# A change to a kernel

A Trainium2 kernel in raw Bass. Each change is traced through the code before it is run; then its result is given, and at the end why.

## The inputs

From the reference program:

~~~python
D_MODEL = 1024
BATCH = 1
SEQ = 512
DEPTH = 1
N_META = 16
BLOCK_Q = 128
EPS = 1e-6
NEG_INF = -1e30
SSM_WIDTH = D_MODEL // 2
SSM_GROUP = 16
SSM_GROUPS = SSM_WIDTH // SSM_GROUP
SSM_STATE = 64
DT_MIN = 1e-3
DT_MAX = 1e-1
ATT_HEADS = 4
QK_DIM = 64
V_DIM = 2 * QK_DIM
ATT_WIDTH = ATT_HEADS * V_DIM
QK_COLS = ATT_HEADS * 2 * QK_DIM
IN_COLS = SSM_WIDTH + 2 * QK_COLS + ATT_WIDTH + 2 * D_MODEL
SPLITS = (SSM_WIDTH,
          SSM_WIDTH + QK_COLS,
          SSM_WIDTH + 2 * QK_COLS,
          SSM_WIDTH + 2 * QK_COLS + ATT_WIDTH,
          SSM_WIDTH + 2 * QK_COLS + ATT_WIDTH + D_MODEL)
D_FF = ((8 * D_MODEL // 3 + 127) // 128) * 128
CONV_W = 3
DEPTH_2 = 2
GLA_HEADS = 4
GLA_DK = D_MODEL // 2 // GLA_HEADS
GLA_DV = D_MODEL // GLA_HEADS
GLA_GATE_RANK = 16
GLA_TAU = 16.0
GLA_CHUNK = 64
NSA_HEADS = 16
NSA_GROUPS = 4
NSA_HPG = NSA_HEADS // NSA_GROUPS
NSA_HEAD_DIM = D_MODEL // NSA_HEADS
CMP_BLOCK = 32
CMP_STRIDE = 16
CMP_HIDDEN = 256
SLC_BLOCK = 64
def setup_inputs(seed=0):
    out = dict(first_inputs(seed))
    for name, value in second_inputs(seed + 1).items():
        if name != "x":
            out[name + "_2"] = value
    return out
def setup_inputs(seed=0):
    import zlib
    import numpy as np
    out = dict(_drawn_inputs(seed))
    spreads = {}
    factors = {'ssm_a_re': 200.0,
     'ssm_glu_b': 8.0,
     'conv_b': 3.193,
     'gla_norm_g_2': 3.464,
     'nsa_cmp_pe_2': 3.792,
     'ssm_a_im': 10.739,
     'ssm_log_dt': 2.73,
     'ssm_b_re': 11.721,
     'ssm_b_im': 19.061,
     'ssm_c_re': 11.363,
     'ssm_c_im': 14.065}
    for name, (base, spread) in spreads.items():
        noise = np.random.default_rng([zlib.crc32(name.encode()), seed]).standard_normal(out[name].shape)
        drawn = base * np.exp(spread * noise) if base else spread * noise
        out[name] = __import__('jax').numpy.asarray(drawn.astype(out[name].dtype))
    for name, factor in factors.items():
        out[name] = (out[name] * factor).astype(out[name].dtype)
    return out
~~~

## The kernel

This version passes the check below. Parts that the changes do not touch are left out, as marked.

~~~python
from contextlib import ExitStack, contextmanager
import itertools
import math
import numpy as np
import concourse.bass as bass
from concourse import mybir
F32 = mybir.dt.float32
I32 = mybir.dt.int32
U32 = mybir.dt.uint32
F32R = mybir.dt.float32r
ALU = mybir.AluOpType
ACT = mybir.ActivationFunctionType
AX = mybir.AxisListType
P = 128
D = 1024
KD = D // P
# ... lines 17 to 19 left out
HALF = T1 // 2
TT = SEQ // P
EPS = 1e-6
LN_EPS = 1e-5
# ... lines 24 to 31 left out
GH = 4
NH = 16
NG = 4
NCMP = 31
NE = 16
# ... lines 37 to 43 left out
SPLITS = 5
# ... lines 45 to 98 left out
        at, out = 0, {}
# ... lines 100 to 108 left out
        self.eng, self.sem, self.n = eng, sem, 0
# ... lines 110 to 133 left out
    def send(self, sp):
        while self.sent < len(self.parts) and (self.sent < RING or self.sent - RING in self.free):
            n = self.sent
            if n == self.held:
                break
            if n >= RING and self.free[n - RING]:
                sp.wait_ge(*self.free[n - RING])
            for view, src in self.parts[n]:
                sp.dma_start(view(self.slot(n)), src() if callable(src) else src).then_inc(self.landed[n % RING], 16)
            self.sent += 1
    def arrived(self, pe, n):
        pe.wait_ge(self.landed[n % RING], self.target[n])
class Split:
    def __init__(self, W, nc, ws, slabs, sizes, hi_done, lo_done, read_by):
        self.W, self.nc, self.ws, self.slabs, self.sizes = W, nc, ws, slabs, sizes
        self.hi_done, self.lo_done, self.read_by, self.slots = hi_done, lo_done, read_by, ws.shape[1]
    def part(self, q, y):
        return self.ws[:, q % self.slots, y, 0:self.sizes[q]].bitcast(F32R)
    def hi(self, act, q):
        self.W.arrived(act, self.slabs[q])
        if q >= self.slots:
            act.wait_ge(*self.read_by[q - self.slots])
        self.nc.scalar.copy(self.part(q, 0), self.W.slot(self.slabs[q])[:, 0:self.sizes[q]]).then_inc(self.hi_done, 1)
    def lo(self, dve, q):
        dve.wait_ge(self.hi_done, q + 1)
        self.nc.vector.tensor_tensor(self.part(q, 1), self.W.slot(self.slabs[q])[:, 0:self.sizes[q]],
                                     self.ws[:, q % self.slots, 0, 0:self.sizes[q]], ALU.subtract).then_inc(self.lo_done, 1)
        self.W.retired_by(self.slabs[q], self.lo_done, q + 1)
    def both(self, pe, q, view):
        pe.wait_ge(self.lo_done, q + 1)
        return [view(self.part(q, y)) for y in range(2)]
# ... lines 165 to 179 left out
class Program:
    def __init__(self, nc, A, places1, places2, root):
        self.nc, self.A, self.p1, self.p2, self.root, self.stage_sems = nc, A, places1, places2, root, []
        self.ps = root.enter_context(nc.psum_tensor("ps", [P, 8, 512], F32))
        self.ring = self.sb(root, "ring", [P, RING, 2048])
        self.ident = self.sb(root, "ident", [P, P])
# ... lines 186 to 190 left out
        self.s5_y = nc.dram_tensor("s5_y", (4, P, C8, NB8), F32).ap()
# ... lines 192 to 198 stand in the diff
        self.W.held = self.n_moe[0][NGRP * EG][0]
# ... lines 200 to 207 left out
        self.W.free = {n: None for n in self.W.free}
    def sem(self, name):
        s = self.nc.alloc_semaphore(name=name)
        self.stage_sems.append(s)
        return s
    def sems(self, tag, *names):
        return [self.sem(f"{tag}_{x}") for x in names]
    def sb(self, ctx, name, shape, dt=F32):
        return ctx.enter_context(self.nc.sbuf_tensor(name, shape, dt))
    def const(self, which, name):
        a, b = (self.p1 if which == 1 else self.p2)[name]
        return self.A[f"const{which}"][:, a:b]
    def fm_slabs(self, w, c0, n, width=256):
        k = w.shape[0] // P
        return [self.W.add((slab_view(k, width), w[:, c0 + i * width:c0 + (i + 1) * width]
                            .rearrange("(k p) w -> p k w", p=P))) for i in range(n)]
    def tm_slabs(self, w, c0=0):
# ... lines 225 to 231 left out
        for it in range(len(units) + 2):
# ... lines 233 to 250 left out
    def weight_order(self):
# ... lines 252 to 266 left out
        self.n_gr = self.fm_slabs(w, 2064, 4)
# ... lines 268 to 275 stand in the diff
        self.n_no = self.tm_slabs(A["nsa_w_out_2"][0])
# ... lines 277 to 279 left out
        for bank, a, b in spans:
# ... lines 281 to 309 left out
    def tm_product(self, pe, slabs, lhsT, done, before=0, bank_free=None):
# ... lines 311 to 362 left out
    def norm_stage(self, tag, tiles, src, dst, dstT, kind, gam, bet, eps, loads=(), to_dram=None, dstT_lo=None):
        nc, ps, W = self.nc, self.ps, self.W
        with self.new_stage() as ctx:
# ... lines 366 to 368 left out
            st = self.lst if kind == "summed" else self.sb(ctx, tag + "_st", [P, 5, 8])
            epsb = self.lneps if kind == "summed" else self.sb(ctx, tag + "_eps", [P, 1])
            loaded, epsset, centred, rs, normed, turned, evac, lo_out, dve_own, act_own = self.sems(
                tag, "loaded", "epsset", "centred", "rs", "normed", "turned", "evac", "lo_out", "dve_own", "act_own")
            read = evac if dstT_lo is None else lo_out
# ... lines 374 to 376 left out
            @block.scalar
# ... lines 378 to 391 stand in the diff
                        link(nc.scalar.activation(junk[0:r], src[0:r, t, :], ACT.Square, **off,
                                                  accum_out=st[0:r, 0, t:t + 1]))
                    link(nc.scalar.activation(st[:, 1, 0:n], st[:, 0, 0:n], ACT.Ln, bias=epsb[:], scale=1 / D))
                    nc.scalar.activation(st[:, 2, 0:n], st[:, 1, 0:n], ACT.Exp, scale=-0.5).then_inc(rs, 1)
# ... lines 396 to 403 left out
            def _(dve):
# ... lines 405 to 425 left out
                    dve.wait_ge(centred, n)
# ... lines 427 to 434 stand in the diff
                        if i >= 2:
                            dve.wait_ge(turned, 2 * (i - 1))
# ... lines 437 to 444 stand in the diff
                        lo_part(i - 1)
# ... lines 446 to 471 left out
    def residual(self, link, t, new, centred, scale=ALPHA):
        st, y = self.lst, self.h[:, t, :].rearrange("p (a c) -> p a c", a=2)
        link(self.nc.vector.scalar_tensor_tensor(y, y, scale, new, ALU.mult, ALU.add, accum_out=st[:, 3, t:t + 1]))
        self.nc.vector.tensor_scalar(st[:, 4, t:t + 1], st[:, 3, t:t + 1], -1 / D, None, ALU.mult).then_inc(centred, 1)
    def squares(self, act, junk, centred):
        for t in range(TT):
            act.wait_ge(centred, t + 1)
            if t:
# ... lines 480 to 485 stand in the diff
            sb = self.sb
            ident = self.ident
# ... lines 488 to 555 left out
            KT = [(META, 0)] + [(P, META + P * t) for t in range(TT)]
# ... lines 557 to 1049 left out
    def attend_stage(self, m):
        nc, ps, W = self.nc, self.ps, self.W
        units = [(hd, i) for hd in range(H1) for i in range(TT + 1)]
        shape = [(META, META, 0)] + [(P, META + P * i, META + P * (i - 1)) for i in range(1, TT + 1)]
        KT = [(META, 0)] + [(P, META + P * t) for t in range(TT)]
# ... lines 1055 to 1224 left out
    def mix_stage(self, m):
        nc, ps, W, A, h = self.nc, self.ps, self.W, self.A, self.h
        with self.new_stage() as ctx:
# ... lines 1228 to 1243 left out
            KT = [(P, META + P * t, t) for t in range(TT)] + [(META, 0, TT)]
# ... lines 1245 to 1410 left out
        nc, ps, W, A, h = self.nc, self.ps, self.W, self.A, self.h
# ... lines 1412 to 1500 left out
        nc, ps, W, h = self.nc, self.ps, self.W, self.h
# ... lines 1502 to 1520 left out
        A, sb = self.A, self.sb
# ... lines 1522 to 1560 left out
    def gla_project(self, m):
        nc, ps, W, A, h = self.nc, self.ps, self.W, self.A, self.h
        with self.new_stage() as ctx:
# ... lines 1564 to 1793 left out
            def _(dve):
# ... lines 1795 to 1838 left out
                for it in range(N + 6):
# ... lines 1840 to 1873 left out
                    if hd is not None:
                        for a in range(2):
                            dve.wait_ge(oh_done, 2 * hd + a + 1)
# ... lines 1877 to 1886 stand in the diff
                    pool.dma_start(to, frm).then_inc(loaded, 16)
                pool.wait_ge(st_done, 2 * N)
                for to, frm in m["ln_loads"]:
                    pool.dma_start(to, frm).then_inc(self.ln_in, 16)
# ... lines 1891 to 1903 left out
    def moe_stage(self, tag, units, next_held, xT, yb, first, ln_loads):
        nc, ps, W, A, h = self.nc, self.ps, self.W, self.A, self.h
        with self.new_stage() as ctx:
# ... lines 1907 to 1971 left out
            def _(pe):
                for t in range(TT + 2):
                    if t < TT:
                        pe.wait_ge(normed, t + 1)
                        for k in range(KD):
# ... lines 1977 to 1979 left out
                            ins = nc.tensor.transpose(ps[:, b, P * (k % 4):P * (k % 4) + P], h[:, t, k * P:(k + 1) * P], self.ident[:])
                            if k % 4 == 3:
# ... lines 1982 to 1988 stand in the diff
# ... lines 1989 to 1996 left out
                    if u >= 0:
                        pe.wait_ge(part_out, u + 1)
# ... lines 1999 to 2019 stand in the diff
# ... lines 2020 to 2100 left out
            def _(act):
# ... lines 2102 to 2111 stand in the diff
                    W.arrived(act, slabs[q])
# ... lines 2113 to 2232 left out
            def _(dve):
# ... lines 2234 to 2259 left out
                def lo_x(blk, q):
# ... lines 2261 to 2274 stand in the diff
                    dve.wait_ge(rh_done, t + 1)
                    V.tensor_tensor(rl[:, t].bitcast(F32R).rearrange("p (k q) -> p k q", k=KD), h[:, t, :].rearrange("p (q k) -> p k q", k=KD),
                                    rh[:, t].rearrange("p (k q) -> p k q", k=KD), ALU.subtract).then_inc(rl_done, 1)
                rest_x(0)
                rest_x(1)
# ... lines 2280 to 2286 stand in the diff
                link(V.tensor_tensor(high[:], two[:, :, :, 0], two[:, :, :, 1], ALU.max))
# ... lines 2288 to 2292 left out
                link(V.reduce_max(gm[:, 1], by4(eq, TT), AX.X))
# ... lines 2294 to 2301 stand in the diff
                                     thr.rearrange("p (g a k) -> p g a k", g=NGRP, a=NGRP), ALU.is_gt))
                link(V.reduce_sum(extra[:], above[:].rearrange("p (g x) -> p g x", g=NGRP), AX.X))
# ... lines 2304 to 2309 left out
                link(V.reduce_sum(slotf[:], by4(over, TT), AX.X))
# ... lines 2311 to 2316 stand in the diff
                link(V.tensor_tensor(w[:], sel[:], s[:], ALU.mult))
                link(V.tensor_tensor(by4(w), by4(w), gsel[:, 0:16].unsqueeze(2).broadcast_to([P, 16, 4]), ALU.mult))
# ... lines 2319 to 2388 left out
                for t in range(TT):
                    V.scalar_tensor_tensor(h[:, t, :], h[:, t, :], ALPHA, rows[:, t, 0:D], ALU.mult, ALU.add).then_inc(h_out, 1)
                V.memset(lst[:], 0.0).then_inc(h_out, 1)
                dve.wait_ge(h_out, TT + 2)
                rest_y(1)
# ... lines 2394 to 2399 stand in the diff
                    sp.dma_start(to, frm).then_inc(loaded, 16)
# ... lines 2401 to 2406 left out
        A, sb = self.A, self.sb
# ... lines 2408 to 2436 left out
    def nsa(self, xT, gb, next_loads):
        sb = self.sb
        m = {"xT": xT, "gb": gb, "ln_loads": next_loads}
        with ExitStack() as at:
            m.update({"qT": sb(at, "nqT", [P, KD, SEQ]), "kd": sb(at, "nkd", [P, 2, NG, SEQ]),
                      "vsw": sb(at, "nvsw", [P, TT, 512]), "gates": sb(at, "ngates", [P, TT, 48]),
                      "kcT": sb(at, "nkcT", [P, NG, NCMP])})
            flat = xT[:].rearrange("p k c -> p (k c)")
            m["kpair"] = [[flat[:, 1024 * (2 * kv + 1 - q):] for q in range(2)] for kv in range(2)]
            with ExitStack() as cc:
                m.update({"o": sb(cc, "no_o", [P, TT, D]), "xh": sb(cc, "nxh", [P, KD, SEQ]), "xl": sb(cc, "nxl", [P, KD, SEQ])})
                self.norm_stage("l1", TILES2, self.h, self.h, m["xh"], "summed", gb[:, 0], gb[:, 1], LN_EPS, dstT_lo=m["xl"])
# ... lines 2449 to 2454 stand in the diff
    def nsa_project(self, m):
        nc, ps, W, A = self.nc, self.ps, self.W, self.A
        with self.new_stage() as ctx:
# ... lines 2458 to 2466 left out
            loaded, pr_done, raw_out, sw_done, rope_done, kc_out, dup, paired, own, cosd, g_done, g_out, g_turned, v_done, v_out, hi_done, lo_done = \
                self.sems("np", "loaded", "pr_done", "raw_out", "sw_done", "rope_done", "kc_out", "dup", "paired", "own", "cos_done",
                          "g_done", "g_out", "g_turned", "v_done", "v_out", "hi_done", "lo_done")
            loads = [(cos, self.const(2, "cos")), (sin, self.const(2, "sin")), (swap[:], self.const(2, "swap"))]
            loads += [(pe_[64 * g:64 * g + 64, :], A["nsa_cmp_pe_2"].rearrange("o t d -> d (o t)")) for g in range(2)]
# ... lines 2472 to 2481 stand in the diff
            def _(pe):
                for it in range(NT + 1):
                    if it < NT:
                        kind, n, i, what = tiles[it]
# ... lines 2486 to 2494 left out
                    if u >= 0 and tiles[u][0] == "rope":
# ... lines 2496 to 2577 left out
                        V.tensor_tensor(m["qT"][:, what[1], :], t2[:, 0], t2[:, 1], ALU.add).then_inc(rope_done, 1)
# ... lines 2579 to 2588 left out
            def _(pool):
                for to, frm in loads:
# ... lines 2591 to 2597 stand in the diff
                        for gp in range(2):
                            for e in range(2):
                                for u in range(2):
# ... lines 2601 to 2609 stand in the diff
                sp.wait_ge(dup, 16 * 8)
                sp.wait_ge(paired, 16 * 32)
    def nsa_compress(self, m):
        nc, ps, W, A = self.nc, self.ps, self.W, self.A
        with self.new_stage() as ctx:
# ... lines 2615 to 2624 left out
            swap = sb(ctx, "cm_swap", [P, P])
# ... lines 2626 to 2631 stand in the diff
                     (cs[:, 0:NCMP], self.const(2, "coscmp")), (cs[:, NCMP:2 * NCMP], self.const(2, "sincmp")),
# ... lines 2633 to 2672 left out
            @block.scalar
# ... lines 2674 to 2679 stand in the diff
                nc.scalar.copy(h1[:].rearrange("p k (g n) -> p (k g) n", g=NG),
                               ps[:, 2, 0:256].rearrange("p (k n) -> p k n", n=32)[:, :, 0:NCMP]).then_inc(h1_out, 1)
# ... lines 2682 to 2692 left out
            def _(pool):
                nc.gpsimd.memset(h1v[:], 0.0).then_inc(zeroed, 1)
                nc.gpsimd.memset(m["vc"][:], 0.0).then_inc(zeroed, 1)
            @block.vector
# ... lines 2697 to 2702 stand in the diff
# ... lines 2703 to 2716 left out
                link(V.tensor_tensor(m["kcT"][:], by4(ps[:, 6, 0:C4]), table(1), ALU.mult))
                link(V.tensor_tensor(m["kcT"][:], m["kcT"][:], t1[:], ALU.add))
# ... lines 2719 to 2721 left out
    def nsa_attention(self, m):
        nc, ps, W = self.nc, self.ps, self.W
        with self.new_stage() as ctx:
            sb = self.sb
            qT, kd, vsw, gates, vc, pcT, kcT = m["qT"], m["kd"], m["vsw"], m["gates"], m["vc"], m["pcT"], m["kcT"]
# ... lines 2727 to 2748 stand in the diff
            self.n_ln += 1
            block = ctx.enter_context(nc.Block())
            def banks_free(pe):
                def free(t):
# ... lines 2753 to 2755 left out
                    elif t == 2:
                        pe.wait_ge(t_out, 2 * N)
                    elif t == 3:
                        pe.wait_ge(lo_out, KD)
# ... lines 2760 to 2778 stand in the diff
                        i = units[n][2]
                        for e in range(2):
                            pe.wait_ge(scaled, 2 * n + e + 1)
                            if n:
                                pe.wait_ge(t_out, 2 * n + e - 1)
# ... lines 2784 to 2795 stand in the diff
                        u, j, i = units[n]
                        bank = 6 + u % 2
                        if n % PAIR == 0 and u >= 2:
                            pe.wait_ge(lo_out, u - 1)
                        pe.wait_ge(t_out, 2 * n + 2)
                        c = 256 * j + 64 * (u // 2)
                        for b in range(i + 1):
                            for e in range(2):
# ... lines 2804 to 2837 stand in the diff
                        nk = P * (units[n][2] + 1)
                        if n >= 2:
# ... lines 2840 to 2846 stand in the diff
                        act.wait_ge(maxed, it + 1)
# ... lines 2848 to 2864 stand in the diff
# ... lines 2865 to 2870 left out
# ... lines 2871 to 2888 stand in the diff
                    if 0 <= n < N:
                        u, j, i = units[n]
                        q, nk = st[:, n % 4], P * (i + 1)
                        dve.wait_ge(exped, 2 * n + 2)
                        link(V.reciprocal(q[:, 4:6], q[:, 2:4]))
                        link(V.tensor_tensor(q[:, 6:8], q[:, 4:6],
                                             gates[:, i, 6 * u:6 * u + 6].rearrange("p (e c) -> p c e", c=3)[:, 1 + j], ALU.mult))
# ... lines 2896 to 2928 stand in the diff
# ... lines 2929 to 2931 left out
# ... lines 2932 to 2937 stand in the diff
                    nc.gpsimd.memset(pc[i], 0.0).then_inc(c_zeroed, 1)
                pool.wait_ge(pv_done, N)
# ... lines 2940 to 2975 left out
~~~

## The check

Each version is built for the chip and then run in the instruction-level simulator with its race detector on. The run must end, and the outputs must be finite and agree with the reference within bounds. A version can fail by a data race, a semaphore race, a deadlock, NaN or inf, wrong values, a read of memory that it has not written, or a refusal by the build. The simulator fills memory that was never written with NaN and refuses most reads of bytes that still belong to an earlier tile.

## Change 1, to the kernel above

~~~diff
--- before.py
+++ after.py
@@ -192,7 +192,7 @@
         self.y_slots = nc.dram_tensor("y_slots", (NB * P, D), F32).ap()
         self.W = Weights(self.ring, self.sems("slab_landed", *range(RING)), self.sem("slab_used"))
         self.out_stored = self.sem("out_stored")
-        self.ln_in, self.squared, self.n_ln = self.sem("ln_in"), self.sem("ln_squared"), 0
+        self.ln_in, self.squared, self.rooted, self.n_ln = self.sem("ln_in"), self.sem("ln_squared"), self.sem("ln_rooted"), 0
         self.stage_sems = []
         self.group = [None] * NX
         self.weight_order()
@@ -268,8 +268,8 @@
         self.n_go = self.tm_slabs(A["gla_w_out_2"][0])
         self.n_moe = [self.moe_slabs(0)]
         w = A["nsa_w_in_2"][0]
+        self.n_nkv = [self.fm_slabs(w, c, 1)[0] for c in (1024, 1280, 1536, 2048)]
         self.n_nq = self.fm_slabs(w, 0, 4)
-        self.n_nkv = [self.fm_slabs(w, c, 1)[0] for c in (1024, 1280, 1536, 2048)]
         self.n_gate = self.fm_slabs(w, 2560, 1, 48)[0]
         self.n_nv = [self.fm_slabs(w, c, 1)[0] for c in (1792, 2304)]
         self.n_cmp = [self.cmp_slabs(A["nsa_w_cmp_k1_2"][0]), self.cmp_slabs(A["nsa_w_cmp_v1_2"][0])]
@@ -378,14 +378,12 @@
             def _(act):
                 for to, frm in loads:
                     act.dma_start(to, frm).then_inc(loaded, 16)
-                if kind == "summed":
-                    act.wait_ge(self.squared, TT * self.n_ln)
-                elif kind:
+                if kind in ("rms", "ln"):
                     act.preload_act_table_set("natural_log_exp_and_others")
                     act.wait_ge(epsset, 2)
-                if kind:
+                if kind in ("rms", "ln"):
                     link = Chain(act, act_own)
-                    for i, (r, t, c0) in enumerate(tiles if kind != "summed" else ()):
+                    for i, (r, t, c0) in enumerate(tiles):
                         if kind == "ln":
                             act.wait_ge(centred, i + 1)
                         off = {"bias": st[0:r, 4, t:t + 1]} if kind == "ln" else {}
@@ -427,8 +425,9 @@
                 if loads:
                     dve.wait_ge(loaded, 16 * len(loads))
                 if kind == "summed":
-                    dve.wait_ge(self.ln_in, 32 * self.n_ln)
-                dve.wait_ge(rs, 1)
+                    dve.wait_ge(self.rooted, 2 * self.n_ln)
+                else:
+                    dve.wait_ge(rs, 1)
                 for i, (r, t, c0) in enumerate(tiles):
                     x = src[0:r, t, :]
                     if kind == "rms":
@@ -437,8 +436,9 @@
                         nc.vector.scalar_tensor_tensor(y[0:r, i % 2, :], x, st[0:r, 2, t:t + 1], gam[0:r, :],
                                                        ALU.mult, ALU.mult).then_inc(normed, 1)
                     else:
-                        link(nc.vector.scalar_tensor_tensor(dst[0:r, t, :], x, st[0:r, 4, t:t + 1], gam[0:r, :],
-                                                            ALU.add, ALU.mult))
+                        if kind == "ln" or t >= 2:
+                            link(nc.vector.scalar_tensor_tensor(dst[0:r, t, :], x, st[0:r, 4, t:t + 1], gam[0:r, :],
+                                                                ALU.add, ALU.mult))
                         nc.vector.scalar_tensor_tensor(dst[0:r, t, :], dst[0:r, t, :], st[0:r, 2, t:t + 1], bet[0:r, :],
                                                        ALU.mult, ALU.add).then_inc(normed, 1)
                     if dstT_lo is not None and i:
@@ -480,6 +480,18 @@
                 act.wait_ge(self.squared, TT * (self.n_ln - 1) + t)
             self.nc.scalar.activation(junk, self.h[:, t, :], ACT.Square, bias=self.lst[:, 4, t:t + 1],
                                       accum_out=self.lst[:, 0, t:t + 1]).then_inc(self.squared, 1)
+        act.wait_ge(self.squared, TT * self.n_ln)
+        self.nc.scalar.activation(self.lst[:, 1], self.lst[:, 0], ACT.Ln, bias=self.lneps[:], scale=1 / D).then_inc(self.rooted, 1)
+        act.wait_ge(self.rooted, 2 * self.n_ln - 1)
+        self.nc.scalar.activation(self.lst[:, 2], self.lst[:, 1], ACT.Exp, scale=-0.5).then_inc(self.rooted, 1)
+    def centre(self, dve, link, gam, t):
+        x = self.h[:, t, :]
+        link(self.nc.vector.scalar_tensor_tensor(x, x, self.lst[:, 4, t:t + 1], gam, ALU.add, ALU.mult))
+    def centre_first(self, dve, link, gam):
+        dve.wait_ge(self.ln_in, 32 * self.n_ln)
+        for t in range(2):
+            dve.wait_ge(self.squared, TT * (self.n_ln - 1) + t + 1)
+            self.centre(dve, link, gam, t)
     def front_stage(self, m):
         nc, ps, W, A, h = self.nc, self.ps, self.W, self.A, self.h
         with self.new_stage() as ctx:
@@ -1877,10 +1889,12 @@
                             V.tensor_tensor(ol[:, 2 * hd + a].bitcast(F32R), oT[:, 2 * hd + a], oh[:, GH * a + hd], ALU.subtract).then_inc(ol_done, 1)
                 for q in range(15, 17):
                     S.lo(dve, q)
+                link(V.memset(self.lneps[:], LN_EPS))
                 link(V.memset(self.lst[:], 0.0))
                 for t in range(TT):
                     dve.wait_ge(y_done, t + 1)
                     self.residual(link, t, ps[:, ybank[t]:ybank[t] + 2, :], centred)
+                self.centre_first(dve, link, m["gb"][:, 0])
             @block.gpsimd
             def _(pool):
                 for to, frm in loads:
@@ -1982,7 +1996,7 @@
                                 ins.then_inc(turned, 1)
                     if t == 1:
                         pe.wait_ge(loaded, 16 * len(loads))
-                        pe.wait_ge(ones_set, 4)
+                        pe.wait_ge(ones_set, 3)
                     u = t - 1
                     if 0 <= u < TT:
                         pe.wait_ge(evac, 2 * u + 2)
@@ -1999,21 +2013,28 @@
                         ins = nc.tensor.matmul(ps[:, 4, NE * u:NE * (u + 1)], part4[:, u % 2], pick, start=True, stop=True)
                 ins.then_inc(lg_done, 1)
                 pe.wait_ge(g_done, 1)
-                pe.wait_ge(ones_set, 2)
+                pe.wait_ge(ones_set, 1)
                 nc.tensor.matmul(ps[:, 5, 0:20], before, gsel[:], start=True, stop=False)
                 for d in range(1, TT + 1):
                     ins = nc.tensor.matmul(ps[:, 5, 4 * d:20], ones[:], gsel[:, 0:20 - 4 * d], start=False, stop=(d == TT))
                 ins.then_inc(cum_done, 1)
+                def gathered(k, a):
+                    for t in range(TT):
+                        ins = nc.tensor.matmul(ps[:, xbank[k], 256 * a:256 * a + 256], (rh, rl)[a][:, t, k * P:(k + 1) * P].bitcast(F32R),
+                                               onehot[:, t].bitcast(F32R), start=(t == 0), stop=(t == TT - 1))
+                    if a:
+                        ins.then_inc(xp_done, 1)
+                pe.wait_ge(rh_done, TT)
+                pe.wait_ge(hot, TT)
+                for k in range(6):
+                    gathered(k, 0)
                 pe.wait_ge(rl_done, TT)
-                pe.wait_ge(hot, TT)
-                for k in range(KD):
-                    if k >= 6:
-                        pe.wait_ge(xp_out, k - 3)
+                for k in range(6):
+                    gathered(k, 1)
+                for k in range(6, KD):
+                    pe.wait_ge(xp_out, k - 3)
                     for a in range(2):
-                        for t in range(TT):
-                            ins = nc.tensor.matmul(ps[:, xbank[k], 256 * a:256 * a + 256], (rh, rl)[a][:, t, k * P:(k + 1) * P].bitcast(F32R),
-                                                   onehot[:, t].bitcast(F32R), start=(t == 0), stop=(t == TT - 1))
-                    ins.then_inc(xp_done, 1)
+                        gathered(k, a)
                 def turn_x(blk, q):
                     if q == 0:
                         pe.wait_ge(x_in[blk % 2], 32 * (blk // 2))
@@ -2102,10 +2123,6 @@
                 link = Chain(act, aown)
                 if first:
                     act.wait_ge(self.zeros_in, 16 * NB)
-                act.wait_ge(ones_set, 1)
-                act.wait_ge(squared, TT * n_ln)
-                link(nc.scalar.activation(lst[:, 1], lst[:, 0], ACT.Ln, bias=self.lneps[:], scale=1 / D))
-                nc.scalar.activation(lst[:, 2], lst[:, 1], ACT.Exp, scale=-0.5).then_inc(rs, 1)
                 def hi(q):
                     if q >= NQ:
                         return
@@ -2261,14 +2278,13 @@
                     dve.wait_ge(xt_hi, 2 * (blk - 2) + q + 1)
                     o, x0 = (xbT[:, blk % 2, y, 4 * q:4 * q + 4, :].rearrange("p k c -> p (k c)") for y in (1, 0))
                     V.tensor_tensor(o.bitcast(F32R), ps[:, 7, :], x0, ALU.subtract).then_inc(xt_lo, 1)
-                V.memset(self.lneps[:], LN_EPS).then_inc(ones_set, 1)
                 V.memset(ones[:], 1.0).then_inc(ones_set, 1)
                 V.memset(gsel[:], 0.0).then_inc(ones_set, 1)
                 V.memset(wr[:, :, NE:32], 0.0).then_inc(ones_set, 1)
-                dve.wait_ge(ln_in, 32 * n_ln)
-                dve.wait_ge(rs, 1)
+                dve.wait_ge(self.rooted, 2 * n_ln)
                 for t in range(TT):
-                    link(V.scalar_tensor_tensor(h[:, t, :], h[:, t, :], lst[:, 4, t:t + 1], yb[:, 0], ALU.add, ALU.mult))
+                    if t >= 2:
+                        self.centre(dve, link, yb[:, 0], t)
                     V.scalar_tensor_tensor(h[:, t, :], h[:, t, :], lst[:, 2, t:t + 1], yb[:, 1], ALU.mult, ALU.add).then_inc(normed, 1)
                 dve.wait_ge(normed, TT)
                 def rest_x(t):
@@ -2280,7 +2296,7 @@
                 lo(0)
                 dve.wait_ge(loaded, 16 * len(loads))
                 dve.wait_ge(s_out, 1)
-                dve.wait_ge(ones_set, 4)
+                dve.wait_ge(ones_set, 3)
                 link(V.tensor_tensor(by4(biased, TT), by4(s, TT), br[:].unsqueeze(1).broadcast_to([P, TT, NE]), ALU.add))
                 two = biased[:].rearrange("p (g a b) -> p g a b", a=2, b=2)
                 link(V.tensor_tensor(top[:, :, 0:2], two[:, :, :, 0], two[:, :, :, 1], ALU.add))
@@ -2294,8 +2310,6 @@
                 V.tensor_tensor(gsel[:, 0:16].rearrange("p (t g) -> p t g", t=TT), by4(eq, TT),
                                 gm[:, 1].unsqueeze(2).broadcast_to([P, TT, NGRP]), ALU.is_ge).then_inc(g_done, 1)
                 dve.wait_ge(g_done, 1)
-                rest_x(2)
-                rest_x(3)
                 dve.wait_ge(cum_done, 1)
                 link(V.tensor_tensor(above[:].rearrange("p (g a k) -> p g a k", g=NGRP, a=NGRP),
                                      ps[:, 5, 16:20].unsqueeze(1).unsqueeze(3).broadcast_to([P, NGRP, NGRP, NX]),
@@ -2311,6 +2325,8 @@
                 for t in range(TT):
                     V.tensor_scalar(onehot[:, t].bitcast(F32R), slots, slotf[:, t:t + 1], None, ALU.is_equal).then_inc(hot, 1)
                 V.tensor_copy(slot[:], slotf[:]).then_inc(slot_done, 1)
+                rest_x(2)
+                rest_x(3)
                 lo(1)
                 lo(2)
                 rank(by4(sel), by4(biased), 16, 2.0)
@@ -2394,6 +2410,7 @@
                 for t in range(TT):
                     dve.wait_ge(back_done, t + 1)
                     self.residual(link, t, ps[:, back[t]:back[t] + 2, :], centred, 1.0)
+                self.centre_first(dve, link, yb[:, 0])
             @block.sync
             def _(sp):
                 for to, frm in loads:
@@ -2449,6 +2466,8 @@
                 self.nsa_project(m)
             m["vc"] = sb(at, "nvc", [P, NG, 256])
             m["pcT"] = sb(at, "npcT", [P, TT, NG, P])
+            m["cb"], m["ib"] = (sb(at, "n" + n, [P, P], mybir.dt.bfloat16) for n in ("cb", "ib"))
+            m["cmask"] = sb(at, "ncmask", [P, TT, NCMP])
             self.nsa_compress(m)
             self.recycle_semaphores()
             self.nsa_attention(m)
@@ -2472,10 +2491,10 @@
             rope = [(self.n_nq[i // 2], i % 2, ("q", i)) for i in range(8)]
             flat = [(self.n_nkv[j], i, (j, i)) for j in range(2) for i in range(2)]
             rope2 = [(self.n_nkv[2 + j], i, ("k", j, i)) for j in range(2) for i in range(2)]
-            tiles = [("rope", *x) for x in rope] + [("flat", *x) for x in flat] + [("rope", *x) for x in rope2]
+            tiles = [("flat", *x) for x in flat] + [("rope", *x) for x in rope2] + [("rope", *x) for x in rope]
             NT = len(tiles)
             nrope = [sum(t[0] == "rope" for t in tiles[:i]) for i in range(NT + 1)]
-            S = Split(W, nc, ws, self.n_nq + self.n_nkv + [self.n_gate] + self.n_nv, [2048] * 8 + [KD * 48] + [2048] * 2,
+            S = Split(W, nc, ws, self.n_nkv + self.n_nq + [self.n_gate] + self.n_nv, [2048] * 8 + [KD * 48] + [2048] * 2,
                       hi_done, lo_done, [(pr_done, 2 * i + 2) for i in range(8)] + [(g_done, 1)])
             block = ctx.enter_context(nc.Block())
             @block.tensor
@@ -2591,7 +2610,6 @@
                     pool.dma_start(to, frm).then_inc(loaded, 16)
             @block.sync
             def _(sp):
-                W.send(sp)
                 for kv in range(2):
                     sp.wait_ge(kc_out, 2 * kv + 2)
                     for half in range(2):
@@ -2601,9 +2619,10 @@
                                     to = m["kpair"][kv][half][64 * e:64 * e + 64, 0:1024].rearrange("p (t g n) -> p g t n", t=8, g=NG)
                                     sp.dma_start(to[:, 2 * u + gp], kc[64 * gp:64 * gp + 64, kv, half, u, e, :]
                                                  .rearrange("p (t n) -> p t n", t=8)).then_inc(paired, 16)
+                W.send(sp)
                 for j in range(2):
                     for i in range(2):
-                        sp.wait_ge(rope_done, 8 + 2 * j + i + 1)
+                        sp.wait_ge(rope_done, 2 * j + i + 1)
                         for g in range(2):
                             a, b = slice(64 * g, 64 * g + 64), slice(64 - 64 * g, 128 - 64 * g)
                             sp.dma_start(kd[b, j, 2 * i + g, :], kd[a, j, 2 * i + g, :]).then_inc(dup, 16)
@@ -2626,6 +2645,11 @@
             loaded, h_done, h_out, turned, h1_out, rep_done, k_done, k_out, sw_done, v_done, v_out, zeroed, own = self.sems(
                 "cm", "loaded", "h_done", "h_out", "turned", "h1_out", "rep_done", "k_done", "k_out", "sw_done", "v_done", "v_out",
                 "zeroed", "own")
+            causal = sb(ctx, "cm_causal", [P, P])
+            anyb = sb(ctx, "cm_any", [P, TT])
+            t_loaded = self.sem("cm_t_loaded")
+            tables = [(causal[:], self.const(2, "causal")), (m["cmask"][:], self.const(2, "cmpmask").rearrange("p (t n) -> p t n", t=TT)),
+                      (anyb[:], self.const(2, "cmpany"))]
             w2 = A["nsa_w_cmp_k2_2"][0].rearrange("(k p) d -> p k d", p=P)
             loads = [(w2k[:, :, 0:64], w2), (w2k[:, :, 64:128], w2),
                      (w2v[:], A["nsa_w_cmp_v2_2"][0].rearrange("(k p) d -> p k d", p=P)),
@@ -2674,6 +2698,8 @@
             def _(act):
                 for to, frm in loads:
                     act.dma_start(to, frm).then_inc(loaded, 16)
+                for to, frm in tables:
+                    act.dma_start(to, frm).then_inc(t_loaded, 16)
                 act.wait_ge(h_done, 1)
                 nc.scalar.activation(hs[:, 0], ps[:, 0, 0:256], ACT.Silu).then_inc(h_out, 1)
                 act.wait_ge(turned, 1)
@@ -2697,6 +2723,11 @@
             def _(dve):
                 link = Chain(dve, own)
                 V = nc.vector
+                V.tensor_copy(m["ib"][:], self.ident[:])
+                dve.wait_ge(t_loaded, 16 * len(tables))
+                V.tensor_copy(m["cb"][:], causal[:])
+                g4 = m["gates"][:].rearrange("p t (h c) -> p t h c", c=3)
+                link(V.tensor_tensor(g4[:, :, :, 0], g4[:, :, :, 0], anyb[:].unsqueeze(2).broadcast_to([P, TT, NH]), ALU.mult))
                 dve.wait_ge(loaded, 16 * len(loads))
                 dve.wait_ge(zeroed, 2)
                 dve.wait_ge(turned, 2)
@@ -2727,22 +2758,19 @@
             pc = [x.rearrange("p (h n) -> p h n", n=32) for y in (m["xT"][:, 6:8].rearrange("p a c -> p (a c)"), self.h[:, TT, :])
                   for x in (y[:, 0:512], y[:, 512:1024])]
             cst = sb(ctx, "na_cst", [P, TT, 3, NH])
-            cmask = sb(ctx, "na_cmask", [P, TT, NCMP])
-            anyb = sb(ctx, "na_any", [P, TT])
-            loads = [(cmask[:], self.const(2, "cmpmask").rearrange("p (t n) -> p t n", t=TT)), (anyb[:], self.const(2, "cmpany"))]
             p = m["xT"][:, 0:6].rearrange("p (s e) c -> p s e c", e=2)
             pT = m["gb"][:].rearrange("p s (e c) -> p s e c", e=2)
             oh, ol = (sb(ctx, "na_" + n, [P, KD, SEQ]) for n in ("oh", "ol"))
             ws = sb(ctx, "na_ws", [P, 2, 2, 2048])
             st = sb(ctx, "na_st", [P, 4, 8])
-            causal = sb(ctx, "na_causal", [P, P])
-            cb, ib = (sb(ctx, "na_" + n, [P, P], mybir.dt.bfloat16) for n in ("cb", "ib"))
-            loaded, masked, s_done, maxed, exped, scaled, t_done, t_out, pv_done, o_done, hi_out, lo_out, \
+            cb, ib, cmask = m["cb"], m["ib"], m["cmask"]
+            s_done, maxed, exped, scaled, t_done, t_out, pv_done, o_done, hi_out, lo_out, \
                 hi_done, lo_done, w_read, y_done, centred, own = self.sems(
-                    "na", "loaded", "masked", "s_done", "maxed", "exped", "scaled", "t_done", "t_out",
+                    "na", "s_done", "maxed", "exped", "scaled", "t_done", "t_out",
                     "pv_done", "o_done", "hi_out", "lo_out", "hi_done", "lo_done", "w_read", "y_done", "centred", "own")
-            c_loaded, c_zeroed, c_even, c_scored, c_read, c_shifted, c_exped, c_scaled, c_turned, c_out = self.sems(
-                "nc", "loaded", "zeroed", "even", "scored", "read", "shifted", "exped", "scaled", "turned", "out")
+            c_zeroed, c_read, c_shifted, c_exped, c_scaled = self.sems("nc", "zeroed", "read", "shifted", "exped", "scaled")
+            CT = (2, 3, 6, 7)
+            product_of = {16 if u == 0 else 8 * u + 12: u for u in range(NH // 2)}
             units = [(u, j, i) for u in range(NH // 2) for j in range(2) for i in (3, 2, 1, 0)]
             N, PAIR = len(units), 8
             S = Split(W, nc, ws, self.n_no, [2048] * 4, hi_done, lo_done, [(w_read, q + 1) for q in range(4)])
@@ -2760,19 +2788,27 @@
                 return free
             @block.tensor
             def _(pe):
-                pe.wait_ge(masked, 2)
                 for it in range(N + 5):
                     if it < N:
                         u, j, i = units[it]
                         nk = P * (i + 1)
                         if it >= 2:
                             pe.wait_ge(exped, 2 * (it - 1))
+                            if it - 2 in CT:
+                                pe.wait_ge(c_read, CT.index(it - 2) + 1)
                         for e in range(2):
                             r = slice(64 * e, 64 * e + 64)
                             nc.tensor.matmul(ps[:, 2 * (it % 2) + e, 0:nk], qT[r, u, P * i:P * (i + 1)],
                                              kd[r, j, u // 2, 0:nk], start=True, stop=False)
                         for e in range(2):
                             ins = nc.tensor.matmul(ps[:, 2 * (it % 2) + e, P * i:nk], ib[:], cb[:], start=False, stop=True)
+                        if it in CT:
+                            c = CT.index(it)
+                            for v in range(NH // 2):
+                                for e in range(2):
+                                    r = slice(64 * e, 64 * e + 64)
+                                    ins = nc.tensor.matmul(ps[:, 2 * (it % 2) + e, 256 + 32 * v:256 + 32 * v + NCMP],
+                                                           qT[r, v, P * c:P * (c + 1)], kcT[r, v // 2, :], start=True, stop=True)
                         ins.then_inc(s_done, 1)
                     n = it - 3
                     if 0 <= n < N:
@@ -2784,12 +2820,17 @@
                             for b in range(i + 1):
                                 ins = nc.tensor.transpose(ps[:, 4 + e, P * b:P * (b + 1)], p[:, n % 3, e, P * b:P * (b + 1)],
                                                           self.ident[:])
+                            if n - 4 in CT:
+                                c = CT.index(n - 4)
+                                pe.wait_ge(c_scaled, c + 1)
+                                for g in (2 * e, 2 * e + 1):
+                                    ins = nc.tensor.transpose(ps[:, 4 + e, 256 + P * (g % 2):256 + P * (g % 2) + P],
+                                                              pc[c][:, 4 * g:4 * g + 4, :].rearrange("p h n -> p (h n)"), self.ident[:])
                             ins.then_inc(t_done, 1)
                     n = it - 4
-                    if n == PAIR:
-                        pe.wait_ge(c_out, TT)
-                    if n > 0 and n % PAIR == 0:
-                        u = n // PAIR - 1
+                    if it in product_of:
+                        u = product_of[it]
+                        pe.wait_ge(t_out, 2 * (CT[-1] + 4) + 2)
                         nc.tensor.matmul(ps[:, 6 + u % 2, :], vc[:, u // 2, P * (u % 2):P * (u % 2) + P], pcT[:, :, u // 2, :],
                                          start=False, stop=True).then_inc(o_done, 1)
                     if 0 <= n < N:
@@ -2804,34 +2845,9 @@
                                 ins = nc.tensor.matmul(ps[64 * e:64 * e + 64, bank, P * i:P * (i + 1)], vsw[:, b, c:c + 64],
                                                        pT[:, n % 2, e, P * b:P * (b + 1)], start=(n % PAIR == 0 and b == 0), stop=False)
                         ins.then_inc(pv_done, 1)
-                    if it < 2 * TT:
-                        i, e = divmod(it, 2)
-                        if e:
-                            pe.wait_ge(c_even, i + 1)
-                        elif i:
-                            pe.wait_ge(c_read, i)
-                        r = slice(64 * e, 64 * e + 64)
-                        for u in range(NH // 2):
-                            ins = nc.tensor.matmul(ps[:, 7, 256 * e + 32 * u:256 * e + 32 * u + NCMP], qT[r, u, P * i:P * (i + 1)],
-                                                   kcT[r, u // 2, :], start=True, stop=True)
-                        ins.then_inc(c_scored if e else c_even, 1)
-                    elif it < 3 * TT:
-                        i = it - 2 * TT
-                        pe.wait_ge(c_scaled, i + 1)
-                        if i:
-                            pe.wait_ge(c_out, i)
-                        else:
-                            pe.wait_ge(c_read, TT)
-                        for g in range(NG):
-                            ins = nc.tensor.transpose(ps[:, 7, P * g:P * (g + 1)], pc[i][:, 4 * g:4 * g + 4, :].rearrange("p h n -> p (h n)"),
-                                                      self.ident[:])
-                        ins.then_inc(c_turned, 1)
                 self.tm_product3(pe, S, 0, 4, (oh, ol), w_read, y_done, banks_free(pe))
             @block.scalar
             def _(act):
-                for to, frm in loads:
-                    act.dma_start(to, frm).then_inc(c_loaded, 16)
-                act.dma_start(causal[:], self.const(2, "causal")).then_inc(loaded, 16)
                 for it in range(N + 7):
                     n = it - 3
                     if 0 <= n < N:
@@ -2840,7 +2856,11 @@
                             act.wait_ge(pv_done, n - 1)
                         for e in range(2):
                             act.wait_ge(t_done, 2 * n + e + 1)
-                            nc.scalar.copy(pT[:, n % 2, e, 0:nk], ps[:, 4 + e, 0:nk]).then_inc(t_out, 1)
+                            ins = nc.scalar.copy(pT[:, n % 2, e, 0:nk], ps[:, 4 + e, 0:nk])
+                            if n - 4 in CT:
+                                ins = nc.scalar.copy(pcT[:, CT.index(n - 4), 2 * e:2 * e + 2, :].rearrange("p g q -> p (g q)"),
+                                                     ps[:, 4 + e, 256:512])
+                            ins.then_inc(t_out, 1)
                     if it < N:
                         i, s = units[it][2], it % 2
                         nk = P * (i + 1)
@@ -2848,17 +2868,12 @@
                         for e in range(2):
                             nc.scalar.activation(p[:, it % 3, e, 0:nk], ps[:, 2 * s + e, 0:nk], ACT.Exp, bias=st[:, it % 4, e:e + 1],
                                                  accum_out=st[:, it % 4, 2 + e:3 + e]).then_inc(exped, 1)
-                    if it >= 2 and it % 2 == 0 and it < 2 + 2 * TT:
-                        i = it // 2 - 1
-                        act.wait_ge(c_shifted, i + 1)
-                        nc.scalar.activation(pc[i][:, :, 0:NCMP], pc[i][:, :, 0:NCMP], ACT.Exp).then_inc(c_exped, 1)
-                    if 2 * TT <= it < 3 * TT:
-                        i = it - 2 * TT
-                        act.wait_ge(c_turned, i + 1)
-                        nc.scalar.copy(pcT[:, i].rearrange("p g q -> p (g q)"), ps[:, 7, :]).then_inc(c_out, 1)
-                    n = it - 6
-                    if n >= 0 and n % PAIR == PAIR - 1:
-                        u = n // PAIR
+                    if it - 1 in CT:
+                        c = CT.index(it - 1)
+                        act.wait_ge(c_shifted, c + 1)
+                        nc.scalar.activation(pc[c][:, :, 0:NCMP], pc[c][:, :, 0:NCMP], ACT.Exp).then_inc(c_exped, 1)
+                    if it - 1 in product_of:
+                        u = product_of[it - 1]
                         act.wait_ge(o_done, u + 1)
                         nc.scalar.copy(oh[:, u].bitcast(F32R), ps[:, 6 + u % 2, :]).then_inc(hi_out, 1)
                     if it in (20, 36):
@@ -2871,18 +2886,26 @@
             def _(dve):
                 link = Chain(dve, own)
                 V = nc.vector
-                V.tensor_copy(ib[:], self.ident[:]).then_inc(masked, 1)
-                dve.wait_ge(loaded, 16)
-                V.tensor_copy(cb[:], causal[:]).then_inc(masked, 1)
                 link(V.memset(self.lst[:], 0.0))
-                dve.wait_ge(c_loaded, 16 * len(loads))
                 g4 = gates[:].rearrange("p t (h c) -> p t h c", c=3)
-                link(V.tensor_tensor(g4[:, :, :, 0], g4[:, :, :, 0], anyb[:].unsqueeze(2).broadcast_to([P, TT, NH]), ALU.mult))
                 for it in range(N + 8):
                     if it < N:
                         i = units[it][2]
                         s, nk = it % 2, P * (i + 1)
                         dve.wait_ge(s_done, it + 1)
+                        if it in CT:
+                            c = CT.index(it)
+                            x = pc[c][:, :, 0:NCMP]
+                            dve.wait_ge(c_zeroed, c + 1)
+                            for e in range(2):
+                                src = ps[:, 2 * (it % 2) + e, 256:512].rearrange("p (h n) -> p h n", n=32)
+                                ins = V.tensor_tensor(x.rearrange("p (h a) n -> p a h n", a=2)[:, e], src[:, :, 0:NCMP],
+                                                      cmask[:, c, :].unsqueeze(1).broadcast_to([P, NH // 2, NCMP]), ALU.add)
+                                if e:
+                                    ins.then_inc(c_read, 1)
+                                else:
+                                    link(ins)
+                            dve.wait_ge(c_read, c + 1)
                         V.tensor_reduce(st[:, it % 4, 0:2], ps[:, 2 * s:2 * s + 2, 0:nk], AX.X, ALU.max, negate=True)\
                             .then_inc(maxed, 1)
                     n = it - 1
@@ -2896,33 +2919,22 @@
                         for e in range(2):
                             x = p[:, n % 3, e, 0:nk]
                             V.tensor_scalar(x, x, q[:, 6 + e:7 + e], None, ALU.mult).then_inc(scaled, 1)
-                    if it % 2 and it < 2 * TT:
-                        i = it // 2
-                        x = pc[i][:, :, 0:NCMP]
-                        dve.wait_ge(c_zeroed, i + 1)
-                        dve.wait_ge(c_scored, i + 1)
-                        for e in range(2):
-                            src = ps[:, 7, 256 * e:256 * e + 256].rearrange("p (h n) -> p h n", n=32)
-                            ins = V.tensor_tensor(x.rearrange("p (h a) n -> p a h n", a=2)[:, e], src[:, :, 0:NCMP],
-                                                  cmask[:, i, :].unsqueeze(1).broadcast_to([P, NH // 2, NCMP]), ALU.add)
-                            if e:
-                                ins.then_inc(c_read, 1)
-                            else:
-                                link(ins)
-                        dve.wait_ge(c_read, i + 1)
-                        link(V.tensor_reduce(cst[:, i, 0], x, AX.X, ALU.max))
-                        V.tensor_tensor(x, x, cst[:, i, 0].unsqueeze(2).broadcast_to([P, NH, NCMP]), ALU.subtract).then_inc(c_shifted, 1)
-                    if it >= 3 and it % 2 and it < 3 + 2 * TT:
-                        i = it // 2 - 1
+                    if it in CT:
+                        c = CT.index(it)
+                        x = pc[c][:, :, 0:NCMP]
+                        dve.wait_ge(c_read, c + 1)
+                        link(V.tensor_reduce(cst[:, c, 0], x, AX.X, ALU.max))
+                        V.tensor_tensor(x, x, cst[:, c, 0].unsqueeze(2).broadcast_to([P, NH, NCMP]), ALU.subtract).then_inc(c_shifted, 1)
+                    if it - 2 in CT:
+                        i = CT.index(it - 2)
                         x = pc[i][:, :, 0:NCMP]
                         dve.wait_ge(c_exped, i + 1)
                         link(V.reduce_sum(cst[:, i, 1], x, AX.X))
                         link(V.reciprocal(cst[:, i, 1], cst[:, i, 1]))
                         link(V.tensor_tensor(cst[:, i, 2], cst[:, i, 1], g4[:, i, :, 0], ALU.mult))
                         V.tensor_tensor(x, x, cst[:, i, 2].unsqueeze(2).broadcast_to([P, NH, NCMP]), ALU.mult).then_inc(c_scaled, 1)
-                    n = it - 7
-                    if n >= 0 and n % PAIR == PAIR - 1:
-                        u = n // PAIR
+                    if it - 2 in product_of:
+                        u = product_of[it - 2]
                         dve.wait_ge(hi_out, u + 1)
                         V.tensor_tensor(ol[:, u].bitcast(F32R), ps[:, 6 + u % 2, :], oh[:, u], ALU.subtract).then_inc(lo_out, 1)
                     if it in (22, 38):
@@ -2932,6 +2944,7 @@
                 for t in range(TT):
                     dve.wait_ge(y_done, t + 1)
                     self.residual(link, t, ps[:, 2 * t:2 * t + 2, :], centred)
+                self.centre_first(dve, link, m["gb"][:, 0])
             @block.gpsimd
             def _(pool):
                 for i in range(TT):
~~~

### Trace

1. Hunks in order.
 - Init: new semaphore `rooted`, created before `self.stage_sems = []`.
 - Weight order: `n_nkv` is added before `n_nq`.
 - `norm_stage`: the "summed" kind drops its ACT root. DVE waits `rooted`, and centring is kept only for t >= 2.
 - `squares`: appends Ln and Exp on `lst`. New helpers `centre` and `centre_first`.
 - GLA: memset of `lneps`, then `centre_first` at the end.
 - MoE: `ones_set` counts drop by one, the gather matmuls are split into high and low passes, the ACT root is removed, `rest_x(2)` and `rest_x(3)` move later, `centre_first` is added.
 - `nsa`: `cb`, `ib` and `cmask` are allocated earlier.
 - Project: tile order changes and `W.send` moves after the pair DMAs.
 - Compress: loads the tables, copies `cb` and `ib`, scales `gates`.
 - Attention: compressed scores go to banks 0..3, columns 256:512; their transposes go to banks 4 and 5; `product_of` replaces the old product schedule.

2. Is the root ordered? With n_ln = 1, the four squares raise `squared` to 4. ACT waits `TT * self.n_ln` = 4, Ln raises `rooted` to 1, `wait_ge(self.rooted, 2 * self.n_ln - 1)` is 1, and Exp makes it 2. With n_ln = 2 the values are 8, 3, 4. The consumers wait `2 * n_ln`. Ln reads all columns of `lst[:, 0]`. Any column beyond those the squares fill would be zero from `V.memset(self.lst[:], 0.0)`, and its result ln(1e-5), which is finite.

3. Who writes `lneps` now? The GLA line `link(V.memset(self.lneps[:], LN_EPS))` comes before the residuals. ACT reaches Ln only after `centred`, which those residuals increment. Could the next memset of `lst` wipe it, if it were a view of `lst`? The earlier MoE also wrote `lneps` and later cleared `lst` before the "summed" norm used `lneps`, so the two are apart.

4. Can `centre` overwrite `h[:, t]` while ACT squares it? For t = 0, n_ln = 1, DVE waits `squared` 1; for t = 1 it waits 2. Each square reads `h[:, t]` and `lst[:, 4, t]` and has completed at that count. The write of `lst[:, 4]` is ordered through `centred` and then `squared`. The next stage's multiply at t = 0 uses the centred tile, and t = 2 and 3 are centred there, so each tile is centred once.

5. Is gamma in place? `centre_first` waits `ln_in` 32 * n_ln. In attention, `pT` is a view of `m["gb"]`. The pool waits `pv_done` N before its later work, so the last `pT` read precedes the load if the unseen loads follow that wait. The old next-stage code needed the same load. DVE made the `ln_in` wait itself, so dropping it from the next stage loses nothing. Whether GLA's `m` holds "gb", and whether `yb` is the loaded buffer at each call, stands in lines left out.

6. MoE counts. `ones_set` is now ones = 1, gsel = 2, wr = 3. PE waits 3 at t == 1, before the `cum` matmuls, so the wait of 1 there is already exceeded. DVE also waits 3. The removed ACT wait of 1 went with the removed Ln.

7. Gather order. PE now writes columns 0:256 of six banks, then columns 256:512, each with `start=(t == 0)`. The Trainium skill's PSUM page says a start clears only written-bits of the bank, not data. The first half's sum is already complete, so it survives. `xp_done` increments only for a = 1, in k order. Does delaying `rest_x(2)` make a cycle? DVE reaches `hot` after `cum_done`, which PE issues before the gather. After `slot_done` DVE runs `rest_x(2)` and `rest_x(3)`, which wait `rh_done` 3 and 4. No printed wait there depends on `xp_done`, so `rl_done` reaches TT. `hot` implies that DVE finished reading bank 5.

8. Project. Tiles 0..3 are flat (slabs nkv[0], nkv[1]), 4..7 rope2, 8..15 q. `Split` lists `n_nkv + n_nq`, so slab q is still read by tiles 2q and 2q+1, matching `(pr_done, 2 * i + 2)`. The rope counts for k are 1..4, matching `2 * j + i + 1`. With `W.send` later, the pair loop needs only the first four slabs. They must have been sent by an earlier stage through the ring lookahead, since all prior slabs are retired by then. The ring size and the earlier sends are left out, as are the tile loop's bank waits and where the flat evacuation waits for `loaded`.

9. Do the pair DMAs now overlap a reader of `xT`? They write all of it. `norm_stage` sends its output to `xh` and `xl`. No printed project line reads `xT`.

10. Compress. `t_loaded` has three DMAs, so 48, and DVE waits 16 * 3 before reading `causal` and `anyb`. `cmask` is read only in the next stage. `ib`, `cb` and `gates` also cross the stage end. About 1.5 KiB is added here and attention shrinks by the `causal` and `any` tiles.

11. Attention scores. `CT` = 2, 3, 6, 7 have i = 1, 0, 1, 0, so nk is 256, 128, 256, 128. Columns 256:512 are free in bank 2*(it%2)+e. The last column is 256 + 224 + 31 = 511. Row half e writes only bank e of the pair, so two row tiles never share a bank. The starts come after each QK group's stop and leave its data alone.

12. Bank reads. For it = 2, DVE waits `s_done` 3, adds the mask, waits `c_read` 1, then takes the max. ACT's Exp waits `maxed` 3, after DVE's PSUM reads of that unit. PE at it = 4 waits `exped` 6 and `c_read` 1. That closes the collision.

13. The softmax chain. DVE at 2 gives `c_shifted` 1; ACT at 3 gives `c_exped` 1; DVE at 4 gives `c_scaled` 1; PE at it = 9 (n = 6) waits `c_scaled` 1. Is n = 6 narrow? i = 1, so the transposes fill 0:256 and the compressed ones 256:512. n = 7, 10, 11 have i = 0, 1, 0. The wait `t_out` 2n + e - 1 covers the previous use of bank 4+e, since the increment sits on the later ACT copy and that queue is strict FIFO.

14. Products. `product_of` = 16:0, 20:1, 28:2, ..., 68:7; PE runs to 68. At 16 PE waits `t_out` 24, reached by ACT at it = 14 with n = 11. Bank 6 still holds u = 0: the u = 2 start is at n = 16, it = 20, and waits `lo_out` 1. ACT copies at 17 and DVE subtracts at 18, both reachable before PE's 20. At 68, ACT acts at 69 (< 71) and DVE at 70 (< 72). Bits stay set, so `start=False` accumulates.

15. Removed waits: `masked`, `loaded`, `c_loaded`, `c_even`, `c_scored`, `c_turned` and `c_out` have no printed user left, and the buffers of the first three come from the compress stage.

16. Weighing: no printed line fails. The riskiest new access is the compressed score in the upper half of the score banks, closed by `pe.wait_ge(c_read, CT.index(it - 2) + 1)` and by DVE's `dve.wait_ge(c_read, c + 1)` before `maxed`. The remaining doubt lies in the project stage's unseen loop and the moved `W.send`, where a stall would be the failure. The forecast is a pass.

Verdict before the run: it passes the check (chance of passing: 79 in 100).

### Result

The version passed the check. It also gave the right result on a Trainium2 chip.

## Why change 1 passed

A near version failed with a data race:

~~~text
PsumBankConflict: PSUM bank conflict (core 0): DVE READ(ps) and the earlier Activation READ(ps) both use PSUM bank 0, partitions 0-31, and nothing orders them: the earlier instruction is Activation instruction #712 and engine DVE is only synchronized with Activation instructions through #711.
Prior Instruction I-16355 : ACT Activation wait:S[na_maxed]>=3 out=[dt.float32@xT_set+2048:[[4096, 128], [1, 256]], dt.float32@na_st_set+18:[[32, 128], [1, 1]]] in=[dt.float32@ps_set:[[4096, 128], [1, 256]], dt.float32@na_st_set+16:[[32, 128], [1, 1]], 1, 0] func=ActivationFunctionType.Exp  update:S[na_exped]++1
[cut]
~~~

From that version to this one:

~~~diff
--- before.py
+++ after.py
@@ -2894,4 +2894,17 @@
                         s, nk = it % 2, P * (i + 1)
                         dve.wait_ge(s_done, it + 1)
+                        if it in CT:
+                            c = CT.index(it)
+                            x = pc[c][:, :, 0:NCMP]
+                            dve.wait_ge(c_zeroed, c + 1)
+                            for e in range(2):
+                                src = ps[:, 2 * (it % 2) + e, 256:512].rearrange("p (h n) -> p h n", n=32)
+                                ins = V.tensor_tensor(x.rearrange("p (h a) n -> p a h n", a=2)[:, e], src[:, :, 0:NCMP],
+                                                      cmask[:, c, :].unsqueeze(1).broadcast_to([P, NH // 2, NCMP]), ALU.add)
+                                if e:
+                                    ins.then_inc(c_read, 1)
+                                else:
+                                    link(ins)
+                            dve.wait_ge(c_read, c + 1)
                         V.tensor_reduce(st[:, it % 4, 0:2], ps[:, 2 * s:2 * s + 2, 0:nk], AX.X, ALU.max, negate=True)\
                             .then_inc(maxed, 1)
@@ -2910,13 +2923,4 @@
                         c = CT.index(it)
                         x = pc[c][:, :, 0:NCMP]
-                        dve.wait_ge(c_zeroed, c + 1)
-                        for e in range(2):
-                            src = ps[:, 2 * (it % 2) + e, 256:512].rearrange("p (h n) -> p h n", n=32)
-                            ins = V.tensor_tensor(x.rearrange("p (h a) n -> p a h n", a=2)[:, e], src[:, :, 0:NCMP],
-                                                  cmask[:, c, :].unsqueeze(1).broadcast_to([P, NH // 2, NCMP]), ALU.add)
-                            if e:
-                                ins.then_inc(c_read, 1)
-                            else:
-                                link(ins)
                         dve.wait_ge(c_read, c + 1)
                         link(V.tensor_reduce(cst[:, c, 0], x, AX.X, ALU.max))
~~~

The weakest place is a score bank read by two engines. At `it` = 2 the banks are `2 * (it % 2) + e`, so 0 and 1. ACT's Exp reads columns 0:256 of bank 0, and DVE's mask add reads columns 256:512 of the same bank. Disjoint columns do not help. The Trainium skill's PSUM page says that two engines on one bank and quadrant collide, reads against reads included.

This version does both mask adds first. The second raises `c_read`; then `dve.wait_ge(c_read, c + 1)` holds back the `V.tensor_reduce` that raises `maxed`. Exp waits `maxed` 3, so DVE's reads of that unit have finished.

The near version placed the adds after the reduce, so `maxed` 3 released Exp while they were still to come. Its message names this pair: an Exp with `wait:S[na_maxed]>=3` and a DVE read of bank 0, with DVE synchronized only through #711, one before #712. In that version the only later DVE wait on ACT before the adds, `dve.wait_ge(exped, 2 * n + 2)` with n = 1, is 4 and covers unit 1, not unit 2. The DVE instruction's own line is cut, but in that version the mask adds are the only DVE reads of bank 0 between the reduce that releases this Exp and the DVE wait on `exped` that covers it, and they are the reads that the repair moves.

PE's reuse of banks 0 and 1 at `it` = 4 waits `exped` 6 and `c_read` 1.

The trace in hindsight. Step 12 decided it: mask add, `c_read` 1, max, then Exp after `maxed` 3. Step 16 named the same line as the one that closes the risk. Step 11 is off by one: the slice of v = 7 is 480:511, so 511 is its end and the last column written is 510; the scores still fit the bank. 

Some steps leaned on left-out lines: step 2 on the columns of `lst`, whose shape is not printed; step 5 on the pool's gamma loads and on "gb" and `yb`; step 8 on earlier slab sends and the tile loop. The simulator pass shows no fault from these in that run: no stall came from the moved `W.send(sp)`, and no race from the earlier centring. The correct chip run is separate evidence.

To carry over. When new scores share a PSUM bank and quadrant with scores that another engine will read, check that every read by the first engine either finishes before the semaphore that releases the second or waits until the second's reads have finished, even where the columns differ and both only read.
